# A change to a kernel

A Trainium2 kernel in Tile. Each change is traced through the code before it is run; then its result is given, and at the end why.

## The inputs

From the reference program:

~~~python
D_MODEL = 1024
BATCH = 1
SEQ = 256
DEPTH = 2
CHUNK = 64
HEAD_DIM = 64
EPS = 1e-6
ATTN_HEADS = 8
ATTN_WIDTH = ATTN_HEADS * HEAD_DIM
LEFT_CHUNKS = 8
BAND_CHUNKS = LEFT_CHUNKS + 1
BAND_LEN = BAND_CHUNKS * CHUNK
MAX_REL = 128
REL_TABLE = MAX_REL + CHUNK
SSM_WIDTH = D_MODEL // 4
SSM_GROUP = 16
SSM_GROUPS = SSM_WIDTH // SSM_GROUP
SSM_STATE = 64
DT_MIN = 1e-3
DT_MAX = 1e-1
RET_HEADS = 4
RET_WIDTH = RET_HEADS * HEAD_DIM
ROPE_BASE = 10000.0
MIX_WIDTH = ATTN_WIDTH + SSM_WIDTH + RET_WIDTH
IN_WIDTH = 3 * ATTN_WIDTH + SSM_WIDTH + 4 * RET_WIDTH
N_GROUPS = 4
EXPERTS_PER_GROUP = 8
N_EXPERTS = N_GROUPS * EXPERTS_PER_GROUP
TOP_K = 2
EXPERT_FF = 256
kernel_name = "hybrid_streaming_encoder_hmoe"
~~~

The reference program's inputs, by name, type and shape:

~~~text
x: float32 [1, 256, 1024]
c: float32 [1, 1024]
norm1_g: float32 [2, 1024]
norm2_g: float32 [2, 1024]
w_ada: float32 [2, 1024, 6144]
b_ada: float32 [2, 6144]
w_in: float32 [2, 1024, 2816]
attn_rel_bias: float32 [2, 8, 192]
ssm_a_re: float32 [2, 16, 64]
ssm_a_im: float32 [2, 16, 64]
ssm_log_dt: float32 [2, 16]
ssm_b_re: float32 [2, 16, 64, 16]
ssm_b_im: float32 [2, 16, 64, 16]
ssm_c_re: float32 [2, 16, 16, 64]
ssm_c_im: float32 [2, 16, 16, 64]
ssm_d: float32 [2, 256]
ssm_w_glu: float32 [2, 256, 256]
ssm_b_glu: float32 [2, 256]
ret_gn_g: float32 [2, 256]
w_out: float32 [2, 1024, 1024]
moe_w_group: float32 [2, 1024, 4]
moe_b_group: float32 [2, 4]
moe_w_expert: float32 [2, 1024, 32]
moe_b_expert: float32 [2, 32]
moe_w_gate: float32 [2, 32, 1024, 256]
moe_w_up: float32 [2, 32, 1024, 256]
moe_w_down: float32 [2, 32, 256, 1024]
final_g: float32 [1024]
~~~

## The kernel

This version passes the check below. Parts that the changes do not touch are left out, as marked.

~~~python
import collections
import contextlib
import numpy as np
import concourse.bacc as bacc
import concourse.bass as bass
import concourse.tile as tile
from concourse import mybir
from concourse.bass_utils import run_bass_kernel_spmd
F32 = mybir.dt.float32
F32R = mybir.dt.float32r
BF16 = mybir.dt.bfloat16
I32 = mybir.dt.int32
AF = mybir.ActivationFunctionType
ALU = mybir.AluOpType
AX = mybir.AxisListType
L = 2
S = 256
D = 1024
NE = 32
# ... lines 20 to 31 stand in the diff
        out[n] = (o, o + w)
        o += w
    return out, o
PAR, NPAR = _cols([("bglu", 2), ("dskip", 2), ("gng", 2), ("bre", 256), ("bim", 256), ("cre", 256), ("cim", 256),
                   ("wglu", 512)])
PRB, NPRB = _cols([("rb", 40), ("wr", 320)])
CST, NCST = _cols([("c", 8), ("g1n", 16), ("g2n", 16), ("bada", 96), ("are", 16), ("aim", 16), ("ldt", 16),
                   ("ident", 128), ("tri", 128), ("iota", 64), ("d8", 8), ("cos", 64), ("sin", 64),
                   ("decay", 16), ("fg", 8)])
def body(tc, I, O):
    nc = tc.nc
    V, G, A, PE, SP = nc.vector, nc.gpsimd, nc.scalar, nc.tensor, nc.sync
    with tc.tile_pool(name="cp", bufs=1) as cp, tc.tile_pool(name="ring", bufs=NW) as ring, \
            tc.tile_pool(name="pp", bufs=2, space=bass.MemoryType.PSUM) as pp:
        cnt = [0]
        def nm(s):
            cnt[0] += 1
# ... lines 49 to 55 stand in the diff
        @contextlib.contextmanager
        def phase(name):
            with tc.tile_pool(name=nm(name), bufs=1, reuse_waits="tile") as a, \
                    tc.tile_pool(name=nm(name), bufs=1, reuse_waits="tile") as b:
                now[:] = name, a, b
                yield
        def sb(shape, tag, dt=F32):
            name, a, b = now
            return (a if tag in FIRST[name] else b).tile(shape, dt, name=nm(tag), tag=tag, bufs=BUFS[name].get(tag, 1))
        def tagged(tag):
            return lambda shape, dt=F32: sb(shape, tag, dt)
        b4, b2, y2, b1_ = (tagged(t) for t in ("b4", "b2", "y2", "b1"))
        def big(dt=F32):
            return sb([128, 2048], "big", dt)
# ... lines 70 to 73 left out
        def wload(src, t=None):
            if t is None:
                t = ring.tile([128, 2048], F32, name=nm("w"), tag="w")
            SP.dma_start(t, src)
# ... lines 78 to 81 left out
        def load_win(l, i):
            return ahead.pop((l, i), None) or wload(I["win"][l, i])
# ... lines 84 to 89 left out
        def wslot():
            i = turn[0] % (NW + NW2 + NW3)
            turn[0] += 1
            if i < NW2:
                return sb([128, 2048], "ring2")
            if i < NW2 + NW:
                return ring.tile([128, 2048], F32, name=nm("w"), tag="w")
            return sb([128, 2048], "ring3")
        def load_gu(l, e, h):
            t = wslot()
            src = I["wgu"][l, e, h] if isinstance(e, int) else I["wgu"][l, bass.ds(e, 1), h].rearrange("o p n -> (o p) n")
            SP.dma_start(t, src)
            return t.rearrange("p (k n) -> p k n", k=4)
        def load_wd(l, e):
            t = wslot().rearrange("p (f n) -> p f n", f=2)
            src = I["moe_w_down"][l, e] if isinstance(e, int) else \
                I["moe_w_down"][l, bass.ds(e, 1)].rearrange("o r n -> (o r) n")
            SP.dma_start(t, src.rearrange("(f p) n -> p f n", p=128))
            return t.rearrange("p f (h n) -> p f h n", h=2)
        def part_gu(l, e, k):
            t = y2([128, 512])
# ... lines 111 to 113 left out
        def part_wd(l, e, f, h):
            t = y2([128, 512])
# ... lines 116 to 130 left out
        def C(n):
            return cst[:, CST[n][0]:CST[n][1]]
# ... lines 133 to 139 left out
        ident = C("ident")
# ... lines 141 to 145 left out
        V.tensor_copy(tri_bf, C("tri"))
        th = cp.tile([128, 8], F32, name="cth")
        A.activation(th, C("c"), AF.Tanh, scale=0.5)
        c1 = cp.tile([128, 8], F32, name="cc1")
        V.scalar_tensor_tensor(c1, th, 1.0, C("c"), op0=ALU.add, op1=ALU.mult)
        V.tensor_scalar(c1, c1, 0.5, None, op0=ALU.mult)
        modT = [cp.tile([128, 48], F32, name=f"modT{l}") for l in range(L)]
        def ada_mm(acc, k, w):
            for t in range(4):
                PE.matmul(acc[32 * t:32 * t + 32, :], c1[:, k:k + 1].to_broadcast([128, 32]), w[:, t * 512:(t + 1) * 512],
# ... lines 156 to 162 left out
        def ada_slot(l, j):
# ... lines 164 to 169 left out
            w = ahead.pop((l, "ada", j), None) or load_ada(l, g, k)
# ... lines 171 to 173 left out
        def ada_row(acc):
            row = y2([128, 512])
# ... lines 176 to 178 left out
        def ada_gate(l, g, acc):
            row = y2([128, 512])
            V.tensor_tensor(row, acc, bias_row.pop((l, g)), op=ALU.add)
            gr = gates[l, g] = b4([128, 1024]) if g == 1 else cp.tile([128, 1024], F32, name=nm("gr2"), tag="gr2")
            for h in range(2):
                o = 32 * (2 * g - 2 + h)
                A.dma_start(gr[:, h * 512:(h + 1) * 512], row[o:o + 32, :].unsqueeze(1).to_broadcast([32, 4, 512]))
            return row
        def ada_biased(l, g, row):
            tp = ps("tr")
# ... lines 189 to 193 left out
            tp = ps("tr")
# ... lines 195 to 201 left out
        def along(v, dst, h):
            p = ps("tr")
            for f in range(4):
                col = v[:, h * 4 + f:h * 4 + f + 1]
                PE.matmul(p[:, f * 128:(f + 1) * 128], col.to_broadcast([128, 128]), ident, start=True, stop=True)
            A.activation(dst[:, h * 512:(h + 1) * 512], p, AF.Copy)
# ... lines 208 to 217 left out
        def mean_square(ss):
            v = sb([128, 2], "ssv")
            V.tensor_tensor(v, ss[:, :, 0], ss[:, :, 1], op=ALU.add)
            V.tensor_scalar(v, v, 1.0 / D, EPS, op0=ALU.mult, op1=ALU.add)
# ... lines 222 to 228 left out
        def rms(dst, eng):
            r = rms_scale(dst[:, 0, 0:512])
            V.tensor_scalar(dst[:, 0], x[:, 0], r[:, 0:1], None, op0=ALU.mult)
            if eng is A:
                A.activation(dst[:, 1], x[:, 1], AF.Copy, scale=r[:, 1:2])
            else:
                V.tensor_scalar(dst[:, 1], x[:, 1], r[:, 1:2], None, op0=ALU.mult)
        def round_(dst, src, scale):
            MAGIC = 12582912.0
            V.tensor_scalar(dst, src, scale, MAGIC, op0=ALU.mult, op1=ALU.add)
            V.tensor_scalar(dst, dst, -MAGIC, None, op0=ALU.add)
        LN2H, LN2L = 0.693359375, -2.12194440e-4
        COEF = [1.0 / 5040, 1.0 / 720, 1.0 / 120, 1.0 / 24, 1.0 / 6, 0.5, 1.0]
        def expm1(src, w, tag):
            xx = sb([128, w], tag + "x")
            V.tensor_scalar(xx, src, -87.3, 88.0, op0=ALU.max, op1=ALU.min)
# ... lines 245 to 272 left out
        def mod2pi(dst, src, n):
            round_(n, src, 1.0 / TWO_PI)
            V.scalar_tensor_tensor(dst, n, -C1, src, op0=ALU.mult, op1=ALU.add)
            V.scalar_tensor_tensor(dst, n, -C2, dst, op0=ALU.mult, op1=ALU.add)
            V.scalar_tensor_tensor(dst, n, -C3, dst, op0=ALU.mult, op1=ALU.add)
            V.tensor_scalar(dst, dst, PI, -PI, op0=ALU.min, op1=ALU.max)
        def sincos(sn, cs, ang, half, neg=False):
            A.activation(sn, ang, AF.Sin, scale=(-1.0 if neg else 1.0))
            A.activation(half, ang, AF.Sin, scale=0.5)
            V.tensor_tensor(half, half, half, op=ALU.mult)
            V.tensor_scalar(cs, half, -2.0, 1.0, op0=ALU.mult, op1=ALU.add)
# ... lines 284 to 290 left out
        def s5_prep():
            ldt = C("ldt")
            _, dt = expm1(ldt, 16, "e1")
            live = sb([128, 16], "live")
            V.tensor_scalar(live, ldt, -87.3, None, op0=ALU.is_ge)
            V.tensor_tensor(dt, dt, live, op=ALU.mult)
            zr = sb([128, 16], "zr")
            V.tensor_tensor(zr, C("are"), dt, op=ALU.mult)
            phi = sb([128, 16], "phi")
            V.tensor_tensor(phi, C("aim"), dt, op=ALU.mult)
# ... lines 301 to 316 left out
            V.tensor_tensor(m2, C("are"), C("are"), op=ALU.mult)
            V.tensor_tensor(t, C("aim"), C("aim"), op=ALU.mult)
# ... lines 319 to 321 left out
            V.tensor_tensor(t, nr, C("are"), op=ALU.mult)
            V.tensor_tensor(t2, ni, C("aim"), op=ALU.mult)
            V.tensor_tensor(t, t, t2, op=ALU.add)
            V.tensor_tensor(co_re, t, m2, op=ALU.mult)
            V.tensor_tensor(t, ni, C("are"), op=ALU.mult)
            V.tensor_tensor(t2, nr, C("aim"), op=ALU.mult)
# ... lines 328 to 333 left out
            V.tensor_scalar(t16, C("iota")[:, 0:16], -1.0, None, op0=ALU.add)
            t16 = t16[:, None, :].to_broadcast([128, 16, 16])
            for src, tc_, ts_ in ((ph, fine_c, fine_s), (ph16, crs_c, crs_s)):
                ang = b1_([128, 16, 16])
                red = b1_([128, 16, 16])
                nn = b1_([128, 16, 16])
                V.tensor_tensor(ang, src.unsqueeze(2).to_broadcast([128, 16, 16]), t16, op=ALU.mult)
                mod2pi(red, ang, nn)
                sincos(ts_, tc_, red, nn, neg=True)
        def s5_layer_prep(l):
# ... lines 344 to 346 left out
            cr = co_re[:, l * 8:(l + 1) * 8].unsqueeze(2).to_broadcast([128, 8, 32])
            ci = co_im[:, l * 8:(l + 1) * 8].unsqueeze(2).to_broadcast([128, 8, 32])
            for q in range(2):
                b1 = b1_([128, 8, 32])
                b2 = b1_([128, 8, 32])
                V.tensor_tensor(b1, bre, (cr, ci)[q], op=ALU.mult)
                V.tensor_tensor(b2, bim, (ci, cr)[q], op=ALU.mult)
                V.tensor_tensor(b1, b1, b2, op=(ALU.subtract, ALU.add)[q])
                z = sb([128, 2, 128], "bT")
                p = ps("tr")
                b1f = b1.rearrange("p t c -> p (t c)")
# ... lines 358 to 360 left out
                bt.append(z)
            ncim = b1_([128, 256])
# ... lines 363 to 365 left out
            hg = sb([128, 2], "hgn")
            V.tensor_scalar(hg, Pm(l, "gng"), 0.5, None, op0=ALU.mult)
            return bt, ncim, hb, hg
        def s5(l, prep, uT, yT):
            E_, z_, end = {}, {}, {}
            def tables(st):
                q = l * 8 + st
                E = E_[st] = b2([128, 2, 256])
                t1 = b1_([128, 16, 16])
                t2 = b1_([128, 16, 16])
                fc = fine_c[:, q, None, :].to_broadcast([128, 16, 16])
                fs = fine_s[:, q, None, :].to_broadcast([128, 16, 16])
                gc = crs_c[:, q, :].unsqueeze(2).to_broadcast([128, 16, 16])
                gs = crs_s[:, q, :].unsqueeze(2).to_broadcast([128, 16, 16])
# ... lines 380 to 387 left out
            def inner(st0):
                bus = [ps("sc").rearrange("p (h s) -> p h s", h=2) for _ in range(2)]
# ... lines 390 to 396 left out
            def scan(st, bu):
                q = l * 8 + st
                E = E_.pop(st)
                m1 = b2([128, 2, 256])
                m2 = b2([128, 2, 256])
                V.tensor_tensor(m1, bu, E[:, 0, None, :].to_broadcast([128, 2, 256]), op=ALU.mult)
                V.tensor_tensor(m2, bu, E[:, 1, None, :].to_broadcast([128, 2, 256]), op=ALU.mult)
# ... lines 404 to 406 left out
                r = radius[:, q:q + 1].to_broadcast([128, 256])
                for c in range(2):
                    V.tensor_tensor_scan(w[:, c], r, m1[:, c], 0.0, ALU.mult, ALU.add)
                z1 = b2([128, 2, 256])
                z2 = m1
                V.tensor_tensor(z1, w, E[:, 0, None, :].to_broadcast([128, 2, 256]), op=ALU.mult)
                V.tensor_tensor(z2, w, E[:, 1, None, :].to_broadcast([128, 2, 256]), op=ALU.mult)
# ... lines 414 to 427 left out
            def finish():
                v = b2([128, 2, 256])
# ... lines 430 to 432 left out
                t = b2([128, 2, 256])
# ... lines 434 to 455 left out
        def attention(l, qT, kT, v, bias, yT):
            s_, p_ = {}, {}
            def scores(hp):
                scs = [ps("sc") for _ in range(2)]
                for a, b, q0, k1 in ((0, 256, 128, 256), (256, 384, 0, 128)):
                    for j, sc in enumerate(scs):
                        o = slice(64 * j, 64 * j + 64)
# ... lines 463 to 466 left out
            def softmax(h, sc):
                s = s_[h] = y2([128, 512])
# ... lines 469 to 479 left out
            def turn(h):
                s = s_.pop(h)
                tp = ps("tr")
# ... lines 483 to 485 left out
                pT = p_[h] = y2([128, 512])
                A.activation(pT[:, 0:384], tp[:, 0:384], AF.Copy)
            def mix(hp):
                op = ps("ac")
                pT = [p_.pop(2 * hp + j) for j in range(2)]
                for t in range(2):
                    for j in range(2):
                        o, hc = 64 * j, slice((2 * hp + j) * 64, (2 * hp + j) * 64 + 64)
                        q, k = ((slice(0, 256), slice(0, 256)), (slice(128, 256), slice(256, 384)))[t]
# ... lines 495 to 499 left out
        def retention(prep, qkr, vgr, yT):
            cos = C("cos").rearrange("p (t f) -> p t f", t=2)
            sin = C("sin").rearrange("p (t f) -> p t f", t=2)
            T_ = {}
            def start():
                T_["q"], T_["k"] = (y2([128, 2, 256]) for _ in range(2))
                T_["s"] = [y2([128, 512])[:, 0:384] for _ in range(4)]
            def rope(t):
                a = T_["a", t] = y2([128, 16, 32])
                b = y2([128, 8, 2, 32])
                qv = qkr[:, t].rearrange("p (h f) -> p h f", f=32)
                qv2 = qkr[:, t].rearrange("p (h j f) -> p h j f", j=2, f=32)
                sb8 = sin[:, t, None, :].to_broadcast([128, 8, 32])
                V.tensor_tensor(a, qv, cos[:, t, None, :].to_broadcast([128, 16, 32]), op=ALU.mult)
# ... lines 514 to 518 left out
            def turn(t):
                af = T_.pop(("a", t)).rearrange("p h f -> p (h f)")
                tp = ps("tr")
                for c in range(4):
                    PE.transpose(tp[:, c * 128:(c + 1) * 128], af[:, c * 128:(c + 1) * 128], ident)
                tk = slice(t * 128, (t + 1) * 128)
                for i, n in enumerate("qk"):
                    A.activation(T_[n][:, :, tk], tp[:, i * 256:(i + 1) * 256].rearrange("p (c s) -> p c s", c=2), AF.Copy)
            def scores(c):
                scs = [ps("sc") for _ in range(2)]
                kTr, qTr = T_["k"], T_["q"]
                for a, b, k0, q0 in ((0, 256, 0, 0), (256, 384, 128, 128)):
                    for j, sc in enumerate(scs):
                        o = slice(64 * j, 64 * j + 64)
                        PE.matmul(sc[:, a:b], kTr[o, c, k0:k0 + 128], qTr[o, c, q0:256], start=True, stop=True,
                                  tile_position=(64 * j, 0))
                for j, sc in enumerate(scs):
                    s = T_["s"][2 * c + j]
                    d = [C("decay")[:, t * 8 + 4 + 2 * c + j:][:, 0:1] for t in range(2)]
                    for t in range(2):
                        q = slice(256 * t, 256 * t + 128)
                        V.scalar_tensor_tensor(s[:, q], sc[:, q], d[t], C("tri"), op0=ALU.mult, op1=ALU.mult)
                    A.activation(s[:, 128:256], sc[:, 128:256], AF.Copy, scale=d[0])
            def mix(t):
                sT = T_["s"]
                yp = ps("tr")
                for h in range(4):
                    ye, vc = yp[:, h * 64:(h + 1) * 64], slice(h * 64, (h + 1) * 64)
                    PE.matmul(ye, sT[h][:, t * 128:(t + 1) * 128], vgr[:, 0, vc], start=True, stop=(t == 0))
                    if t:
                        PE.matmul(ye, sT[h][:, 256:384], vgr[:, 1, vc], start=False, stop=True)
                y = b1_([128, 4, 64])
                V.tensor_tensor(y, yp[:, 0:256].rearrange("p (h e) -> p h e", h=4),
                                C("decay")[:, t * 8:t * 8 + 4].unsqueeze(2).to_broadcast([128, 4, 64]), op=ALU.mult)
                mu = sb([128, 4], "rmu")
                V.tensor_reduce(mu, y, axis=AX.X, op=ALU.add)
                V.tensor_scalar(mu, mu, 1.0 / 64, None, op0=ALU.mult)
                V.tensor_tensor(y, y, mu.unsqueeze(2).to_broadcast([128, 4, 64]), op=ALU.subtract)
                sq = b1_([128, 4, 64])
                V.tensor_tensor(sq, y, y, op=ALU.mult)
                var = sb([128, 4], "rvar")
                V.tensor_reduce(var, sq, axis=AX.X, op=ALU.add)
                V.tensor_scalar(var, var, 1.0 / 64, EPS, op0=ALU.mult, op1=ALU.add)
                r = rsqrt(var, 4, "rv")
                V.tensor_tensor(y, y, r.unsqueeze(2).to_broadcast([128, 4, 64]), op=ALU.mult)
                tg = T_["g", t] = b1_([128, 256])
# ... lines 565 to 568 left out
            def out(t):
                tg = T_.pop(("g", t))
                tp = ps("tr")
                for c in range(2):
                    PE.transpose(tp[:, c * 128:(c + 1) * 128], tg[:, c * 128:(c + 1) * 128], ident)
                tk = slice(t * 128, (t + 1) * 128)
# ... lines 575 to 590 left out
        def product(a, get_w, ks, turned, evac, step, banks=None, last=True):
            pt = banks or [ps("mm") for _ in range(2)]
            n = len(ks)
            whs = {}
            def half(i, t):
                k = ks[i]
                first, end = banks is None and i == 0, last and i == n - 1
                if turned:
                    for f in range(2):
                        fs = slice((2 * t + f) * 128, (2 * t + f + 1) * 128)
# ... lines 601 to 603 left out
                else:
                    ts_ = slice(t * 128, (t + 1) * 128)
# ... lines 606 to 610 left out
            for i in range(n):
                whs[i] = split_w(get_w(ks[i]))
                half(i, 0)
                if not last or i < n - 3:
                    half(i, 1)
                elif i == n - 1:
                    done(0)
                    for j in range(n - 3, n):
                        half(j, 1)
# ... lines 620 to 622 left out
        def mixing(l, pre, xn, r4):
            todo = collections.defaultdict(list)
            def at(g, f, *args):
                todo[g].append((f, args))
            def run(g):
                for f, args in todo.pop(g, ()):
                    f(*args)
            with tc.manual_schedule(engines={mybir.EngineType.PE}):
# ... lines 631 to 637 left out
                yT = [big(F32R).rearrange("p (c s) -> p c s", c=8) for _ in range(2)]
# ... lines 639 to 645 left out
                h2 = [early(F32R).rearrange("p (c s) -> p c s", c=8) for _ in range(2)]
                sh, a = mod(l, 0), sb([128, 8], "acol")
                V.scalar_tensor_tensor(a, mod(l, 1), 1.0, Pm(l, "g1n"), op0=ALU.add, op1=ALU.mult)
                for c in range(0, 8, 2):
                    p = ps("tr").rearrange("p (c s) -> p c s", c=2)
# ... lines 651 to 653 left out
                    h = y2([128, 2, 256])
# ... lines 655 to 663 left out
                for k2 in range(4):
                    for k in (0, 1):
                        for f in range(2):
                            fs = slice(k * 256 + f * 128, k * 256 + (f + 1) * 128)
# ... lines 668 to 706 left out
                qT = b4([128, 4, 256])
                kT = b4([128, 4, 256])
                v = b4([128, 2, 512])
                att = {}
                def attend():
                    bias = [sb([128, 1024], "r4").rearrange("p (h k) -> p h k", h=4) for _ in range(2)]
# ... lines 713 to 721 left out
                def to_token(dst):
                    return lambda t, p: A.activation(dst[:, t], p, AF.Copy)
# ... lines 724 to 739 left out
                def out_chunk(k):
                    bank[:] = product(yT, out_w(0), [k], False, None, lambda i: None, banks=list(bank) or None, last=False)
                fill = [(out_chunk, (k,)) for k in (6, 7, 4, 5)]
                def next_fill():
                    if fill:
                        f, args = fill.pop(0)
# ... lines 746 to 755 left out
                def to_x(h):
                    hs = slice(h * 512, (h + 1) * 512)
                    def evac(t, p):
                        tmp = y2([128, 512])
                        V.tensor_tensor(tmp, p, gr1[:, hs], op=ALU.mult)
                        V.tensor_tensor(x[:, t, hs], x[:, t, hs], tmp, op=ALU.add)
# ... lines 762 to 765 left out
                squares.append(ss)
                scr = y2([128, 512])
# ... lines 768 to 772 left out
        def route_prep(l):
# ... lines 774 to 777 left out
            p = ps("tr")
            for k in range(8):
                PE.matmul(p[0:40, 0:1], wr[:, k, :], sh2[:, k:k + 1], start=(k == 0), stop=(k == 7))
            lc = cp.tile([40, 1], F32, name=nm("lc"), tag="lc")
            A.activation(lc, p[0:40, 0:1], AF.Copy)
            V.tensor_tensor(wr, wr, a2.unsqueeze(2).to_broadcast([128, 8, 40]), op=ALU.mult)
            rbs[l] = lc
        def route_bias(l):
            p = ps("tr")
            PE.matmul(p[:, 0:40], rbs[l].to_broadcast([40, 128]), ident[0:40, 0:40], start=True, stop=True)
            V.tensor_tensor(Pm(l, "rb"), Pm(l, "rb"), p[:, 0:40], op=ALU.add)
        def route(l, filler, scaled):
            wr = Pm(l, "wr").rearrange("p (k n) -> p k n", k=8)
# ... lines 791 to 797 stand in the diff
                return p
            def logits(h, t):
                for c in range(4):
                    PE.matmul(pl[:, t * 40:(t + 1) * 40], xT[h, t][:, c * 128:(c + 1) * 128], wr[:, 4 * h + c, :],
                              start=(h + c + t == 0), stop=(h == 1 and c == 3), skip_group_check=True)
            ss = squares.pop()
            scr = y2([128, 512])
            row_squares(ss, 1, 0, scr)
            for h, t in ((0, 0), (0, 1), (1, 0)):
                p = turned(h, t)
                A.activation(xT[h, t], p, AF.Copy)
            logits(0, 0)
            p = turned(1, 1)
            logits(0, 1)
            filler(1)
            scr = y2([128, 512])
# ... lines 814 to 816 left out
            V.tensor_copy(xT[1, 1], p)
# ... lines 818 to 826 left out
            def flat(a):
                return a.rearrange("p n e -> p (n e)")
            def wide(a):
                return a.unsqueeze(2).to_broadcast([128, 10, 8])
            def first_max(src, tag):
                m = sb([128, 10], tag + "m")
                V.tensor_reduce(m, src, axis=AX.X, op=ALU.max)
                at_ = sb([128, 10, 8], tag + "a")
                V.tensor_tensor(at_, src, wide(m), op=ALU.is_equal)
                V.tensor_tensor(at_, at_, C("d8")[:, None, :].to_broadcast([128, 10, 8]), op=ALU.mult)
                f = sb([128, 10], tag + "f")
                V.tensor_reduce(f, at_, axis=AX.X, op=ALU.max)
# ... lines 839 to 845 stand in the diff
            m2, at2, f2 = first_max(ev2, "b")
            def experts_of(a, w):
                return a.rearrange("p (t g) e -> p t g e", t=2)[:, :, 0:4, 0:w]
            o4 = oh1.rearrange("p (t g) e -> p t g e", t=2)[:, :, 4, 0:4].unsqueeze(3).to_broadcast([128, 2, 4, 8])
            at3 = sb([128, 10, 8], "at3")
            V.scalar_tensor_tensor(flat(at3), flat(oh1), 8.0, flat(at2), op0=ALU.mult, op1=ALU.max)
            V.tensor_tensor(experts_of(at3, 8), experts_of(at3, 8), o4, op=ALU.mult)
            mb = sb([128, 2, 32], "mb", dt=BF16)
            V.tensor_tensor(mb.rearrange("p t (g e) -> p t g e", g=4), experts_of(at3, 8),
                            experts_of(f2.unsqueeze(2), 1).to_broadcast([128, 2, 4, 8]), op=ALU.is_ge)
            pq = ps("tr")
            PE.matmul(pq[:, 0:32], tri_bf, mb[:, 0], start=True, stop=True)
            PE.matmul(pq[:, 32:64], ones_bf, mb[:, 0], start=True, stop=False)
            PE.matmul(pq[:, 32:64], tri_bf, mb[:, 1], start=False, stop=True)
            posm = sb([128, 2, 32], "posm")
            V.tensor_tensor(posm, pq[:, 0:64].rearrange("p (t e) -> p t e", t=2), mb, op=ALU.mult)
            cmi = sb([128, 1], "cmi", dt=I32)
# ... lines 863 to 868 stand in the diff
                V.tensor_tensor(ge, lg[:, :, 32:36], m5[:, :, 4:5].to_broadcast([128, 2, 4]), op=ALU.subtract)
                e = sb([128, 2, 5], "ee")
                V.tensor_tensor(e.rearrange("p t g -> p (t g)"), m2, m1, op=ALU.subtract)
                A.activation(ge, ge, AF.Exp)
                A.activation(e, e, AF.Exp)
                gs = sb([128, 2], "gs")
                V.tensor_reduce(gs, ge, axis=AX.X, op=ALU.add)
                w1 = sb([128, 2, 5], "w1")
                V.tensor_scalar(w1, e, 1.0, None, op0=ALU.add)
                V.tensor_tensor(w1, w1, gs.unsqueeze(2).to_broadcast([128, 2, 5]), op=ALU.mult)
# ... lines 879 to 885 stand in the diff
                V.tensor_tensor(flat(both), flat(both), flat(wa), op=ALU.add)
                V.tensor_tensor(comb.rearrange("p t (g e) -> p t g e", g=4), experts_of(both, 8), o4, op=ALU.mult)
            def order():
                pc = ps("ac")
                PE.matmul(pc[:, 0:32], ones_bf, mb[:, 0], start=True, stop=False)
                PE.matmul(pc[:, 0:32], ones_bf, mb[:, 1], start=False, stop=True)
                cnt = sb([128, 32], "cnt")
                V.tensor_copy(cnt, pc[:, 0:32])
# ... lines 894 to 909 stand in the diff
                V.tensor_copy(numi, num)
                posd, comd = sb([128, 2, DYN], "posd"), sb([128, 2, DYN], "comd")
                for t in range(2):
                    sorted_(posd[:, t], posm[:, t, FIX:NE])
                for t in range(2):
                    sorted_(comd[:, t], comb[:, t, FIX:NE])
                V.memset(less, 0.0)
                V.tensor_scalar(less[:, FIX:NE], rank, HEAVY + 0.5, float(CAP - LIGHT), op0=ALU.is_gt, op1=ALU.mult)
                V.tensor_tensor(cnt, cnt, less, op=ALU.add)
                cm = sb([128, 1], "cm")
                V.tensor_reduce(cm, cnt, axis=AX.X, op=ALU.max)
                V.tensor_copy(cmi, cm)
                return numi, posd, comd
            less = sb([128, 32], "less")
            return posm, comb, cmi, r, weights, order, less
        def matrix(D_, at, pos, w):
            n = pos.shape[2]
            for t in range(2):
                V.tensor_tensor(D_[:, t, at:at + n * w].rearrange("p (e s) -> p e s", s=w),
                                C("iota")[:, None, 0:w].to_broadcast([128, n, w]),
                                pos[:, t].unsqueeze(2).to_broadcast([128, n, w]), op=ALU.is_equal)
        def experts(posm, comb, xhi, xlo, a2, sh2, gr2, l, ahead=True, D0=None, between=None, order=None, more=True,
                    late=None):
            hg, Dm = {}, {}
            rounds = []
            if ahead:
                numi, posd, comd = order
                _, num = nc.values_load_multi_w_load_instructions(
                    numi[0:1, :], engines=(mybir.EngineType.SP,), min_val=FIX, max_val=NE - 1,
                    skip_runtime_bounds_check_because="sums of a permutation's 0/1 rows times FIX..NE-1")
                at_ = {"fixed": 0, "heavy": FIX, "light": FIX + HEAVY}
# ... lines 941 to 957 stand in the diff
                gathered(blk, slice(0, rounds[last[blk]][1] + 128), 1)
            def gathered(blk, ss, n):
                pc = {}
                w = ss.stop - ss.start
                for c0 in range(0, 8, n):
                    for i in range(0, 4, 2):
                        for c in range(c0, c0 + n):
                            if i == 0:
                                pc[c] = ps(("tr", "ac")[c // 2 % 2])[:, 0:w]
                            cs = slice(c * 128, (c + 1) * 128)
                            for t in range(2):
                                PE.matmul(pc[c], (xlo if i else xhi)[:, t, cs], Dm[blk][:, t, ss],
# ... lines 970 to 976 stand in the diff
                        else:
                            V.tensor_scalar(h, pc[c], a2[:, c:c + 1], sh2[:, c:c + 1], op0=ALU.mult, op1=ALU.add)
            def slots(r):
                blk, po, w, _, cmb, es = rounds[r]
                Dc = b1_([128, 2, 128])
                for t in range(2):
                    G.tensor_tensor(Dc[:, t].rearrange("p (e s) -> p e s", s=w),
                                    Dm[blk][:, t, po:po + 128].bitcast(F32).rearrange("p (e s) -> p e s", s=w),
                                    cmb[:, t].unsqueeze(2).to_broadcast([128, len(es), w]), op=ALU.mult)
                tp = ps("tr")
                for t in range(2):
# ... lines 988 to 1006 stand in the diff
                    PE.matmul(gu[o:o + w, :], hg[blk, k][:, po + o:po + o + w],
                              ws[k // 4][j][:, k % 4] if ahead else part_gu(l, es[j], k),
                              start=(k == 0), stop=(k == 7), tile_position=(0, o))
                si = b1_([128, 256])
                A.activation(si, gu[:, 0:256], AF.Silu)
                act = b1_([128, 256])
                V.scalar_tensor_tensor(act, gu[:, 256:512], cw, si, op0=ALU.mult, op1=ALU.mult)
                return act
            def turned(act):
                tq = ps("mm")
                for f in range(2):
                    PE.transpose(tq[:, f * 128:(f + 1) * 128], act[:, f * 128:(f + 1) * 128], ident)
                aT = b1_([128, 256])
                A.activation(aT, tq[:, 0:256], AF.Copy)
                return aT
            def down(r, aT):
# ... lines 1023 to 1029 stand in the diff
                    PE.matmul(yp[h][o:o + w, :], aT[:, f * 128 + o:f * 128 + o + w],
                              wd[j][:, f, h] if ahead else part_wd(l, es[j], f, h),
                              start=(f == 0), stop=(f == 1), tile_position=(0, o))
                return yp
            def outputs(yp, end=False):
                out = []
                for h in range(2):
                    y = y2([128, 512]) if end else sb([128, 512], "y")
                    V.tensor_tensor(y, yp[h], gr2[:, h * 512:(h + 1) * 512], op=ALU.mult)
                    if end:
                        out.append((y, None))
                        continue
                    yh = y2([128, 512], F32R)
                    A.activation(yh, y, AF.Copy)
                    yl = y2([128, 512], F32R)
                    V.tensor_tensor(yl, y, yh.bitcast(F32), op=ALU.subtract)
                    out.append((yh, yl))
                return out
            def scatter(sT, ys):
                for h, (yh, yl) in enumerate(ys):
                    hs = slice(h * 512, (h + 1) * 512)
                    for t in range(2):
                        p = ps(("ac", "tr")[h])
                        to = sT[:, t * 128:(t + 1) * 128]
                        if yl is None:
                            PE.matmul(p, to.bitcast(F32), yh, start=True, stop=True)
                        else:
                            PE.matmul(p, to, yh, start=True, stop=False)
                            PE.matmul(p, to, yl, start=False, stop=True)
# ... lines 1059 to 1066 stand in the diff
            sTs, ys, aT = {}, {}, {}
            def downs(r, end=False):
                ys[r] = outputs(down(r, aT.pop(r)), end)
            def scatters(n):
                for r in sorted(ys)[:len(ys) - n]:
                    scatter(sTs.pop(r), ys.pop(r))
            def run(rs):
                with tc.manual_schedule(engines={mybir.EngineType.PE}):
                    for r in rs:
                        blk, po, _, _, _, es = rounds[r]
                        if r == 0:
# ... lines 1078 to 1106 stand in the diff
            gr2 = gates[l, 2]
            turn[0] = 0
            nxt = [(k, load_ada(l + 1, 0, k, wslot())) for k in range(8)] if more else []
            acc = ps("ac") if more else None
            def filler(n):
                for k, w in nxt[:n]:
                    ada_mm(acc, k, w)
                    if k == 7:
                        ada_finish(l + 1, 0, ada_row(acc))
                del nxt[:n]
            sh2, a2 = mod(l, 3), a2s[l]
            xhi = big(F32R).rearrange("p (t d) -> p t d", t=2)
            xlo = big(F32R).rearrange("p (t d) -> p t d", t=2)
            def scaled(r):
                for t in range(2):
                    for h in range(2):
                        hs = slice(h * 512, (h + 1) * 512)
                        if t and h:
                            G.tensor_scalar(xhi[:, t, hs], x[:, t, hs], r[:, t:t + 1], None, op0=ALU.mult)
                        else:
# ... lines 1127 to 1146 stand in the diff
                        experts(posr, comb, xhi, xlo, a2, sh2, gr2, l, ahead=False)
            fg = []
            def late():
                fg.append(big())
                for h in range(2):
                    along(cst[:, CST["fg"][0]:CST["fg"][1]], fg[0], h)
            experts(posm, comb, xhi, xlo, a2, sh2, gr2, l, D0=D0, between=overflow, order=ordered, more=more,
                    late=None if more else late)
            if not more:
                final(fg[0])
            if more:
                fetch(l + 1)
        def final(fg):
            out = O["out"].rearrange("o (t p) d -> p (o t) d", p=128)
            o = big().rearrange("p (t d) -> p t d", t=2)
            ss = sb([128, 2, 2], "ss")
            scr = y2([128, 512])
# ... lines 1164 to 1169 left out
            for t in range(2):
                for h in (1, 0):
                    hs = slice(h * 512, (h + 1) * 512)
# ... lines 1173 to 1183 left out
        for l in range(L):
            more = l + 1 < L
            with phase("mix"):
                xn = early().rearrange("p (t d) -> p t d", t=2)
                r4 = [sb([128, 2, 512], "r4") for _ in range(2)]
# ... lines 1189 to 1193 left out
            with phase("moe"):
                moe(l, more)
            if more:
                load_prb(l + 1, SP)
def _constants():
# ... lines 1199 to 1206 left out
    decay = np.concatenate([0.125 * np.exp(lg * tok), np.exp(-lg * tok)], axis=2).astype(f)
    out = {
        "ident": np.eye(128, dtype=f), "tri": (p[:, None] <= p[None, :]).astype(f),
        "iota": np.broadcast_to(np.arange(1, CAP + 1, dtype=f), (128, CAP)),
# ... lines 1211 to 1215 left out
def prepare(inp):
# ... lines 1217 to 1236 left out
    for l in range(L):
        wr = np.concatenate([inp["moe_w_expert"][l], inp["moe_w_group"][l], np.zeros((D, 4), f)], axis=1)
# ... lines 1239 to 1242 left out
        for n, src, perm in (("bre", "ssm_b_re", (0, 1, 2)), ("bim", "ssm_b_im", (0, 1, 2)),
                             ("cre", "ssm_c_re", (0, 2, 1)), ("cim", "ssm_c_im", (0, 2, 1))):
            a = inp[src][l].transpose(perm).reshape(8, 2, 64, 16)
# ... lines 1246 to 1268 left out
    bias = np.stack([rb[:, :, off], rb[:, :, dia]], axis=2)
    bias = np.ascontiguousarray(bias.transpose(0, 3, 1, 2, 4)).reshape(L, 128, 2048)
    badar = np.repeat(inp["b_ada"].reshape(L, 3, 4, 1, 512)[:, 1:], 32, axis=3).reshape(L, 2, 128, 512)
# ... lines 1272 to 1276 left out
def kernel(**inputs):
    arrays = prepare(inputs)
    nc = bacc.Bacc("TRN2", target_bir_lowering=False, num_devices=1, dynamic_dma_scratch_size=1024)
    I = {}
    feed = {}
    for n, a in arrays.items():
        a = np.ascontiguousarray(a)
        feed[f"in_{n}_dram"] = a
        I[n] = nc.dram_tensor(f"in_{n}_dram", a.shape, mybir.dt.from_np(a.dtype), kind="ExternalInput").ap()
    O = {"out": nc.dram_tensor("out_0_dram", (1, S, D), F32, kind="ExternalOutput").ap()}
# ... lines 1287 to 1290 left out
~~~

## The check

Each version is built for the chip and then run in the instruction-level simulator with its race detector on. The run must end, and the outputs must be finite and agree with the reference within bounds. A version can fail by a data race, a semaphore race, a deadlock, NaN or inf, wrong values, a read of memory that it has not written, or a refusal by the build. The simulator fills memory that was never written with NaN and refuses most reads of bytes that still belong to an earlier tile. Tile gives a tile its slot at its first write; tiles of one tag take their slots in the order in which the code first writes them, while other ready work may be reordered; a deadlock over slots is found when the kernel is built.

## Change 1, to the kernel above

~~~diff
--- before.py
+++ after.py
@@ -20,12 +20,13 @@
 CAP = 64
 FIX, HEAVY, LIGHT = 6, 6, 32
 DYN = NE - FIX
+HALF = 3
 ORDER = ["fixed"] * 3 + ["light", "heavy"] * 3 + ["light"] * 2
 EPS = 1e-6
 PRIO = 200
 NW = 7
 NW2 = 8
-NW3 = 2
+NW3 = 4
 def _cols(spec):
     out, o = {}, 0
     for n, w in spec:
@@ -49,7 +50,7 @@
             return f"{s}_{cnt[0]}"
         BUFS = {"mix": {"early": 3, "b2": 13, "bT": 2, "r4": 2, "big": 2, "b4": 4, "y2": 8, "b1": 6, "wh": 5,
                         "mx": 4, "smx": 4},
-                "moe": {"ring2": NW2, "ring3": NW3, "big": 2, "b4": 1, "b2": 8, "y2": 4, "b1": 8, "cw": 3},
+                "moe": {"ring2": NW2, "ring3": NW3, "big": 2, "D": 2, "hg": 8, "y2": 4, "b1": 4, "sT": 3, "cw": 3},
                 "prep": {"b1": 4}}
         FIRST = {"mix": {"early", "par", "b2", "bT", "uT", "r4"}, "moe": {"ring2"}, "prep": set()}
         now = []
@@ -791,7 +792,7 @@
             xT = {}
             pl = ps("sc")
             def turned(h, t):
-                xT[h, t] = b2([128, 512])
+                xT[h, t] = y2([128, 512])
                 p = ps("tr")
                 for c in range(4):
                     PE.transpose(p[:, c * 128:(c + 1) * 128], x[:, t, (4 * h + c) * 128:(4 * h + c + 1) * 128], ident)
@@ -839,7 +840,7 @@
                 return m, at_, f
             ev = lg.rearrange("p t (g e) -> p (t g) e", e=8)
             m1, at1, f1 = first_max(ev, "a")
-            oh1, oh2 = sb([128, 10, 8], "oh1"), sb([128, 10, 8], "oh2")
+            oh1 = sb([128, 10, 8], "oh1")
             V.tensor_tensor(oh1, at1, wide(f1), op=ALU.is_equal)
             ev2 = sb([128, 10, 8], "ev2")
             V.scalar_tensor_tensor(flat(ev2), flat(oh1), -1e30, flat(ev), op0=ALU.mult, op1=ALU.add)
@@ -863,6 +864,7 @@
             comb = sb([128, 2, 32], "comb")
             filler(2)
             def weights():
+                oh2 = sb([128, 10, 8], "aa")
                 V.tensor_tensor(oh2, at2, wide(f2), op=ALU.is_equal)
                 m5 = m1.rearrange("p (t g) -> p t g", t=2)
                 ge = sb([128, 2, 4], "ge")
@@ -879,7 +881,7 @@
                 V.reciprocal(w1, w1)
                 w2 = sb([128, 2, 5], "w2")
                 V.tensor_tensor(w2, w1, e, op=ALU.mult)
-                wa, both = sb([128, 10, 8], "wa"), sb([128, 10, 8], "both")
+                wa, both = sb([128, 10, 8], "ev2"), sb([128, 10, 8], "at3")
                 for o, oh, w in ((wa, oh1, w1), (both, oh2, w2)):
                     V.tensor_tensor(o, oh, w.rearrange("p t g -> p (t g)").unsqueeze(2).to_broadcast([128, 10, 8]),
                                     op=ALU.mult)
@@ -894,16 +896,24 @@
                 own = C("iota")[:, FIX - 1:NE - 1]
                 key = sb([128, DYN], "key")
                 V.scalar_tensor_tensor(key, cnt[:, FIX:NE], 64.0, own, op0=ALU.mult, op1=ALU.subtract)
-                sq = [128, DYN, DYN]
-                tmp, oh = sb(sq, "sqa"), sb(sq, "sqb")
+                H = DYN // 2
+                sq = [128, H, DYN]
+                def square():
+                    return y2([128, 512])[:, 0:H * DYN].rearrange("p (a b) -> p a b", a=H)
+                halves = [slice(0, H), slice(H, DYN)]
+                tmp, ohs = square(), [square() for _ in halves]
                 rank = sb([128, DYN], "rank")
-                V.tensor_tensor(tmp, key[:, None, :].to_broadcast(sq), key.unsqueeze(2).to_broadcast(sq), op=ALU.is_ge)
-                V.tensor_reduce(rank, tmp, axis=AX.X, op=ALU.add)
-                V.tensor_tensor(oh, C("iota")[:, 0:DYN].unsqueeze(2).to_broadcast(sq),
-                                rank[:, None, :].to_broadcast(sq), op=ALU.is_equal)
+                for hv in halves:
+                    V.tensor_tensor(tmp, key[:, None, :].to_broadcast(sq), key[:, hv].unsqueeze(2).to_broadcast(sq),
+                                    op=ALU.is_ge)
+                    V.tensor_reduce(rank[:, hv], tmp, axis=AX.X, op=ALU.add)
+                for hv, oh in zip(halves, ohs):
+                    V.tensor_tensor(oh, C("iota")[:, hv].unsqueeze(2).to_broadcast(sq),
+                                    rank[:, None, :].to_broadcast(sq), op=ALU.is_equal)
                 def sorted_(dst, src):
-                    V.tensor_tensor(tmp, oh, src[:, None, :].to_broadcast(sq), op=ALU.mult)
-                    V.tensor_reduce(dst, tmp, axis=AX.X, op=ALU.add)
+                    for hv, oh in zip(halves, ohs):
+                        V.tensor_tensor(tmp, oh, src[:, None, :].to_broadcast(sq), op=ALU.mult)
+                        V.tensor_reduce(dst[:, hv], tmp, axis=AX.X, op=ALU.add)
                 num = sb([128, DYN], "num")
                 sorted_(num, own)
                 numi = sb([128, DYN], "numi", dt=I32)
@@ -941,17 +951,17 @@
                 for r, kind in enumerate(ORDER):
                     i, n, w = at_[kind], *((4, LIGHT) if kind == "light" else (2, CAP))
                     at_[kind] += n
-                    blk, po = (0, r) if i < FIX else (1 + (r - FIX // 2) // 4, (r - FIX // 2) % 4)
+                    blk, po = r // 2, r % 2
                     j = slice(i - FIX, i - FIX + n) if i >= FIX else slice(i, i + n)
                     pos, cmb = (posd[:, :, j], comd[:, :, j]) if i >= FIX else (posm[:, :, j], comb[:, :, j])
                     rounds.append((blk, po * 128, w, pos, cmb, [num[e - FIX] if i >= FIX else e for e in range(i, i + n)]))
             else:
                 for r in range(16):
                     j = slice(2 * r, 2 * r + 2)
-                    rounds.append((r // 4, r % 4 * 128, CAP, posm[:, :, j], comb[:, :, j], [2 * r, 2 * r + 1]))
+                    rounds.append((r // 2, r % 2 * 128, CAP, posm[:, :, j], comb[:, :, j], [2 * r, 2 * r + 1]))
             last = {r[0]: i for i, r in enumerate(rounds)}
             def gather(blk):
-                Dm[blk] = b4([128, 2, 512], F32R)
+                Dm[blk] = sb([128, 2, 256], "D", F32R)
                 for b, po, w, pos, _, _ in rounds:
                     if b == blk:
                         matrix(Dm[blk], po, pos, w)
@@ -970,7 +980,7 @@
                                           start=(i + t == 0), stop=(i + t == 3))
                     for c in range(c0, c0 + n):
                         if (blk, c) not in hg:
-                            hg[blk, c] = b2([128, 512])
+                            hg[blk, c] = sb([128, 256], "hg")
                         h = hg[blk, c][:, ss]
                         if c % 2 or n > 1 and c in (0, 2):
                             A.activation(h, pc[c], AF.Identity, bias=sh2[:, c:c + 1], scale=a2[:, c:c + 1])
@@ -988,19 +998,14 @@
                     PE.transpose(tp[:, t * 128:(t + 1) * 128], Dc[:, t], ident)
                 cw = sb([128, 1], "cw")
                 V.tensor_reduce(cw, tp[:, 0:256], axis=AX.X, op=ALU.add)
-                sT = b1_([128, 256], F32R)
+                sT = sb([128, 256], "sT", F32R)
                 V.tensor_scalar(sT, tp[:, 0:256], 0.0, None, op0=ALU.is_gt)
                 return cw, sT
-            loaded = {}
-            def loads(r):
-                es = rounds[r][5]
-                loaded["gu", r] = [[load_gu(l, e, h) for e in es] for h in range(2)]
-                loaded["wd", r] = [load_wd(l, e) for e in es]
             def gate_up(r, cw):
                 blk, po, w, _, _, es = rounds[r]
                 gu = ps("mm")
                 if ahead:
-                    ws = loaded.pop(("gu", r), None) or [[load_gu(l, e, h) for e in es] for h in range(2)]
+                    ws = [[load_gu(l, e, h) for e in es] for h in range(2)]
                 for k, j in [(k, j) for k in range(8) for j in range(len(es))] if ahead else \
                         [(k, j) for j in range(len(es)) for k in range(8)]:
                     o = w * j
@@ -1023,7 +1028,7 @@
                 _, _, w, _, _, es = rounds[r]
                 yp = [ps("sc") for _ in range(2)]
                 if ahead:
-                    wd = loaded.pop(("wd", r), None) or [load_wd(l, e) for e in es]
+                    wd = [load_wd(l, e) for e in es]
                 for h, f, j in [(h, f, j) for h in range(2) for f in range(2) for j in range(len(es))] if ahead else \
                         [(h, f, j) for j in range(len(es)) for h in range(2) for f in range(2)]:
                     o = w * j
@@ -1059,8 +1064,8 @@
                         V.tensor_tensor(x[:, t, hs], x[:, t, hs], p, op=ALU.add)
             if not ahead:
                 for r in range(16):
-                    if r % 4 == 0:
-                        gather(r // 4)
+                    if r % 2 == 0:
+                        gather(r // 2)
                     cw, sT = slots(r)
                     scatter(sT, outputs(down(r, turned(gate_up(r, cw)))))
                 return
@@ -1078,29 +1083,26 @@
                             Dm[0] = D0
                             gathered(0, slice(0, 256), 4)
                         elif po == 0:
+                            scatters(0)
                             for q in list(aT):
                                 downs(q)
-                            scatters(1)
                             gather(blk)
+                        if late and r == len(rounds) - 1:
+                            late()
                         cw, sTs[r] = slots(r)
                         act = gate_up(r, cw)
-                        if r == 0:
-                            gathered(0, slice(256, rounds[last[0]][1] + 128), 1)
                         scatters(0)
                         for q in list(aT):
                             downs(q)
                         aT[r] = turned(act)
-                        if late and r == len(rounds) - 2:
-                            late()
                         if len(es) == 4:
+                            scatters(0)
                             downs(r, r == len(rounds) - 1)
-                            scatters(1)
                     for q in list(aT):
                         downs(q)
                     scatters(0)
-            half = last[1] + 1
+            half = last[HALF] + 1
             run(range(half))
-            loads(half)
             between()
             run(range(half, len(rounds)))
         def moe(l, more):
@@ -1127,20 +1129,19 @@
                             A.activation(xhi[:, t, hs], x[:, t, hs], AF.Copy, scale=r[:, t:t + 1])
             with tc.manual_schedule(engines={mybir.EngineType.PE, mybir.EngineType.DVE}):
                 posm, comb, cmi, r, weights, order, less = route(l, filler, scaled)
-                D0 = b4([128, 2, 512], F32R)
+                D0 = sb([128, 2, 256], "D", F32R)
                 matrix(D0, 0, posm[:, :, 0:4], CAP)
                 for h in range(2):
                     hs = slice(h * 512, (h + 1) * 512)
                     for t in range(2):
                         V.scalar_tensor_tensor(xlo[:, t, hs], x[:, t, hs], r[:, t:t + 1], xhi[:, t, hs].bitcast(F32),
                                                op0=ALU.mult, op1=ALU.subtract)
-                matrix(D0, 4 * CAP, posm[:, :, 4:FIX], CAP)
             weights()
             ordered = order()
             def overflow():
                 n = nc.values_load(cmi[0:1, 0:1], min_val=0, max_val=S)
                 with tc.If(n > CAP):
-                    posr = sb([128, 2, 32], "posr")
+                    posr = sb([128, 10, 8], "oh1").rearrange("p n e -> p (n e)")[:, 0:64].rearrange("p (t e) -> p t e", t=2)
                     V.tensor_tensor(posr, posm, less.unsqueeze(1).to_broadcast([128, 2, 32]), op=ALU.add)
                     with tc.For_i(0, S // CAP, 1):
                         V.tensor_scalar(posr, posr, -float(CAP), None, op0=ALU.add)
~~~

### Trace

1. The hunks in order, without judgement.
- Constants: `HALF = 3` is new, and `NW3` goes from 2 to 4, so ring3 has four slots of 8 KiB.
- `BUFS["moe"]`: b4 and b2 go; D 2, hg 8, sT 3 come; b1 goes from 8 to 4.
- `turned` in `route`: xT moves from b2 to y2.
- `oh2`, `wa`, `both` move onto tags aa, ev2, at3.
- `order()`: the 26x26 squares become two 13x26 halves in y2 tiles.
- Rounds: block is `r // 2`, offset `r % 2 * 128`; D is [128, 2, 256], hg [128, 256], sT has its own tag.
- `loads`/`loaded` are removed.
- `run`: scatters, `late()` and the half split move.
- `moe`: D0 holds four experts; posr takes tag oh1.

2. Rounds by hand. `ORDER` has 3 + 6 + 2 = 11 entries: fixed 0-2, light 3, 5, 7, 9, 10, heavy 4, 6, 8. Blocks are 0,0,1,1,2,2,3,3,4,4,5, so `last` = {0:1, 1:3, 2:5, 3:7, 4:9, 5:10}. Each round is 128 columns wide (4x32 or 2x64). Block 1 mixes fixed round 2 (posm[4:6], width 64) at column 0 with light round 3 at column 128, and `matrix(Dm[blk], po, pos, w)` takes width per round. The last block gathers `slice(0, 128)` only, and round 10 reads columns 0 to 127. Every hg read `po+o:po+o+w` ends at 256 or below.

3. Does D0 still cover its block? `matrix(D0, 0, posm[:, :, 0:4], CAP)` writes 4x64 = 256 columns, which are rounds 0 and 1. The dropped `posm[:, :, 4:FIX]` part is written by `gather(1)`, as block 1 contains round 2. `gathered(0, slice(0, 256), 4)` then reads only written bytes.

4. xT in y2 with four slots. First writes in `route` run: scr, xT00, xT01, xT10, the second scr, then xT11 through `V.tensor_copy(xT[1, 1], p)`. The tile() call for xT11 precedes the second scr, but the slot is given at the write. The second scr can take the first scr's slot, last used by `row_squares(ss, 1, 0, scr)`. xT11 can take scr's or xT00's; `logits(0, 0)` was issued on PE before. The lines around the second scr are left out. A filler row for k == 7 is one further short-lived y2 tile. No cycle follows from the printed lines.

5. Reused router tags. `oh2` on aa takes at1's slot; at1's only reader is `V.tensor_tensor(oh1, at1, wide(f1), ...)`, earlier. `wa` on ev2 follows `first_max(ev2, "b")`. `both` on at3 follows the mb comparison, at3's last read. `oh2` reads at2, which has tag ba and is intact. m1 and m2 have their own tags. Shapes are all [128, 10, 8] F32. Closed.

6. posr on oh1. oh1 is read last in `weights()`: by the (wa, oh1, w1) product and through o4 by the comb product. `weights()` precedes `overflow`. posr is 64 of 80 columns, viewed as [128, 2, 32], and fully written by `V.tensor_tensor(posr, posm, ...)` before the loop subtracts. Nothing reads oh1 afterwards.

7. `order()` in halves. H = 13, and 13 * 26 = 338 fits in 512. tmp[i, j] = key_j >= key_i for i in the half, reduced over j into `rank[:, hv]`; both halves finish before `oh` is built from all of rank. `C("iota")[:, hv]` gives 1..13 then 14..26, equal to the old `0:DYN`. `sorted_` fills `dst[:, 0:13]` and `dst[:, 13:26]`. tmp's rewrite after each reduce is a tracked dependency. Three y2 tiles of four are live and no other y2 tile is written inside `order()`. Values agree.

8. Expert slots, rounds 0 to 3.
- Round 0: Dc, si, act, aT fill the four b1 slots.
- Round 1: Dc, si, act take the first three; `downs(0)` reads aT0 on PE before `turned(act)`, so aT1 can take the fourth.
- Round 2: `scatters(0)` issues scatter 0, `downs(1)` makes ys[1], `gather(1)` reuses hg slots whose last readers are gate_up(0) and gate_up(1), already issued; later `scatters(0)` issues scatter 1.
- Round 3: `downs(2)`, then scatter 2, then `downs(3)`.

Each `outputs` takes four y2 tiles, and the scatter that frees them is now always issued on PE before the next `down`. At most two sT tiles live, against three. The two D slots rotate after both rounds of the block two back.

9. Could PE block on something behind it? `down(r)` waits for its two "sc" banks, held until `outputs` of the previous round has read them; that waits for y2 slots freed by an earlier scatter. Weight loads follow the PE order: gate_up(r), then down(q). A light round needs 8 loads for gate_up and 4 for down, against 19 ring slots (8 + 7 + 4), matching `turn[0] % (NW + NW2 + NW3)`. No cycle.

10. Half and overflow. `half = last[3] + 1 = 8`, so the second run begins at round 8 with po = 0 and gathers block 4 anew. The first run ends with `downs` and `scatters(0)`, so no D, hg, aT, sT or y2 tile crosses the If. The inner path does 16 rounds, 8 blocks, `gather(r // 2)` at even r, with four b1 tiles per round and y2 tiles for `part_gu` and `part_wd`. Removing `loads(half)` leaves gate_up and down loading for themselves; no reader of `loaded` remains.

11. `late()`: the fg tile is a third big with two slots, so it needs xhi or xlo to be finished. Block 5 is now gathered at r = 10, and `if late and r == len(rounds) - 1` stands after `gather(blk)`. The last readers of xhi and xlo are thus issued on PE before `along`. At the old place, r = 9, the fg write and gather 5 would have been in the wrong order; the move closes that.
`final(fg[0])` runs after it and its own `big()` takes the other slot.

12. Operands: hg is F32 as before; D and sT keep F32R, produced by V; G reads only SBUF in `slots`; nothing new puts G on PSUM. gathered(0) uses two "tr" and two "ac" tiles, w = 256, one bank each.

13. Space in bytes per partition. Added: ring3 16384, D 4096, hg 8192, sT 3072 = 31744. Removed: b4 4096, b2 16384, b1 4096, squares 5408, oh2/wa/both 960, posr 256 = 31200. Net is about +544.
Large printed tiles after: rings 155648 (19 slots), big 16384, D/hg/y2/b1/sT 27648, y 2048, so 201728. cst, gr2 and the small tags add to that; x, the S5 tables and others are allocated in lines left out. The Trainium skill's SBUF page gives 224 KiB active per partition and 16 KiB of descriptor scratch, which this kernel sets to 1024 bytes. The total is close to the limit and cannot be closed exactly, but growth is about half a KiB.

14. Weighing. No printed access reads unwritten or stale bytes, and no slot cycle appears. The riskiest new access is fg's slot over xhi/xlo, closed by `late()` coming after `gather(blk)` at r = 10. The remaining doubt is the space of +544 bytes, then y2 pressure in the omitted lines of `route`. The forecast is a pass.

Verdict before the run: it passes the check (chance of passing: 84 in 100).

### Result

The version passed the check. It also gave the right result on a Trainium2 chip.

## Why change 1 passed

A near version deadlocked:

~~~text
DeadlockException: Deadlock detected!
Tile big_3290_11571 (needed by I-11577, InstActivation from kernel.py::208) is waiting for a slot of tag 'big' of pool 'moe_2021' (bufs=2); all of that tag's slots are held by big_2022_7630, big_2023_7631.
Tile tr_3307_11630 (needed by I-11631, InstMatmult from kernel.py::1062) is waiting for a slot of tag 'tr' of pool 'pp' (bufs=2); all of that tag's slots are held by tr_3291_11572, tr_3292_11578.
Tile y2_3303_11618 (needed by I-11619, InstActivation from kernel.py::1048) is waiting for a slot of tag 'y2' of pool 'moe_2021' (bufs=4); all of that tag's slots are held by y2_3286_11562, y2_3287_11564, y2_3300_11612, y2_3301_11614.
[cut]
~~~

From that version to this one:

~~~diff
--- before.py
+++ after.py
@@ -1084,8 +1084,10 @@
                             gathered(0, slice(0, 256), 4)
                         elif po == 0:
+                            scatters(0)
                             for q in list(aT):
                                 downs(q)
-                            scatters(1)
                             gather(blk)
+                        if late and r == len(rounds) - 1:
+                            late()
                         cw, sTs[r] = slots(r)
                         act = gate_up(r, cw)
@@ -1094,9 +1096,7 @@
                             downs(q)
                         aT[r] = turned(act)
-                        if late and r == len(rounds) - 2:
-                            late()
                         if len(es) == 4:
+                            scatters(0)
                             downs(r, r == len(rounds) - 1)
-                            scatters(1)
                     for q in list(aT):
                         downs(q)
~~~

The riskiest place is the tile `fg.append(big())`. In `moe`, tag `big` has two slots, held by `xhi` and `xlo`, and every `gathered` reads both. The change puts at most two rounds in each block (`blk, po = r // 2, r % 2`), so the last block, 5, is gathered at r = 10. In the kernel before the change it was block 2, gathered at r = 7, so `late()` at r = 9 was safe.

The near version kept `late()` at `r == len(rounds) - 2`, that is 9, before `gather(5)`. Its message agrees: `big_3290_11571` waits for `big_2022_7630` and `big_2023_7631`, likely `xhi` and `xlo`. Inside `run`, `tc.manual_schedule(engines={mybir.EngineType.PE})` makes PE run in code order. The two `tr` banks, likely `along`'s, wait for that copy; a later PE matmul, likely a scatter, waits for `tr`; `gather(5)`, which would release `xhi` and `xlo`, stands behind it. The `y2` wait is likely a consequence, its tiles awaiting that scatter.

Here `late()` stands after `gather(blk)` at `r == len(rounds) - 1`, so the last reads of `xhi` and `xlo` precede `along` on PE. The deciding rule, a slot given at the first write, is stated under The check, and the message shows that write waiting for slots still held. The added `scatters(0)` lines also issue the scatter before the next `downs`; no run shows them alone (not run).

The trace in hindsight. The forecast was right. Step 11 decided it: it found the third `big` tile, dated `gather` of block 5 to r = 10, and said the old place, r = 9, was wrong.

Step 5 is false: "at1's only reader is" the `oh1` comparison; inside `first_max`, `at_` is also read by the in-place multiply and by `V.tensor_reduce(f, at_, ...)`, all earlier. Step 8 is false: "Each `outputs` takes four y2 tiles"; with `end` set, round 10, it takes two. Step 12's two "tr" and two "ac" tiles are the count for one group of four chunks; over its eight chunks `gathered(0)` takes four of each.

Step 4 rested on left-out lines of `route` and step 13 could not form the whole total. The pass settles both doubts: the space fits and `y2` with four slots suffices.

To carry over. When a change regroups rounds into smaller blocks, find again the round at which the last block is gathered, and check that the PE work for any tile taking over the gather's source slots is issued after that gather.
